# A change to a kernel

A Trainium2 kernel in raw Bass. Each change is traced through the code before it is run; then its result is given, and at the end why.

## The inputs

From the reference program:

~~~python
D_MODEL = 1024
BATCH = 1
SEQ = 256
DEPTH = 1
HEAD_DIM = 64
N_HEADS = D_MODEL // HEAD_DIM
N_HEADS_SB = N_HEADS // 2
N_HEADS_DIL = N_HEADS - N_HEADS_SB
D_SB = N_HEADS_SB * HEAD_DIM
D_DIL = N_HEADS_DIL * HEAD_DIM
DIL_PATTERNS = ((128, 1), (512, 4), (2048, 16))
BLOCK = 128
N_BUCKETS = 32
MAX_DISTANCE = 2048
N_EXPERTS = 16
N_GROUPS = 4
EXPERTS_PER_GROUP = N_EXPERTS // N_GROUPS
TOP_K = 2
D_FF_EXPERT = 1024
ALPHA = (2.0 * DEPTH) ** 0.25
BETA = (8.0 * DEPTH) ** -0.25
LN_EPS = 1e-5
NEG_INF = -1e30
CTX_LEN = 256
GRID_W = 64
N_RET_HEADS = 4
RET_QK_DIM = 256
RET_V_DIM = 512
RET_CHUNK = 128
N_MLA_HEADS = 8
MLA_Q_RANK = 384
MLA_KV_RANK = 256
MLA_QK_NOPE = 128
MLA_QK_ROPE = 64
MLA_V_DIM = 128
Q_BLOCK = 128
N_EXPERTS_2 = 32
TOP_K_2 = 4
D_FF_EXPERT_2 = D_MODEL
SWIGLU_LIMIT = 7.0
SWIGLU_ALPHA = 1.702
MOE_BLOCK = 128
ROPE_BASE = 10000.0
EPS = 1e-6
_drawn_inputs = setup_inputs
def setup_inputs(seed=0):
    out = dict(first_inputs(seed))
    for name, value in second_inputs(seed + 1).items():
        if name != "x":
            out[name + "_2"] = value
    return out
def setup_inputs(seed=0):
    import zlib
    import numpy as np
    out = dict(_drawn_inputs(seed))
    spreads = {}
    factors = {'b_router': 5.929,
     'norm1_g_2': 7.927,
     'norm2_g_2': 3.806,
     'ada_b_2': 3.651,
     'mla_q_norm_g_2': 8.0,
     'mla_w_uq_2': 3.077,
     'mla_kv_norm_g_2': 8.0,
     'router_b_2': 6.555,
     'exp_b_gu_2': 22.782,
     'exp_b_down_2': 64.0,
     'final_norm_g_2': 8.149}
    for name, (base, spread) in spreads.items():
        noise = np.random.default_rng([zlib.crc32(name.encode()), seed]).standard_normal(out[name].shape)
        drawn = base * np.exp(spread * noise) if base else spread * noise
        out[name] = __import__('jax').numpy.asarray(drawn.astype(out[name].dtype))
    for name, factor in factors.items():
        out[name] = (out[name] * factor).astype(out[name].dtype)
    return out
~~~

## The kernel

This version passes the check below. Parts that the changes do not touch are left out, as marked.

~~~python
import math
from contextlib import ExitStack
import numpy as np
import concourse.bass as bass
from concourse import mybir
F32 = mybir.dt.float32
I32 = mybir.dt.int32
ALU = mybir.AluOpType
ACT = mybir.ActivationFunctionType
AX_X = mybir.AxisListType.X
P = 128
T = 256
TC = T // P
D = 1024
KC = D // P
HD = 64
HEADS = 8
SLOTS = 6
SLOT = 4096
BUF = 2048
CAP = 64
FF = 1024
# ... lines 23 to 31 left out
MH, QR, KVR, NOPE, ROPE, MV = 8, 384, 256, 128, 64, 128
LIMIT, SWIGLU = 7.0, 1.702
# ... lines 34 to 41 left out
VEC = {}
_row = 0
for _name, _rows in (("g_sb", 4), ("g_dil", 4), ("n1g", 8), ("n2g", 8), ("qng", 3), ("kvg", 2), ("c", 8),
                     ("cctx", 8), ("ada_b", 48)):
# ... lines 46 to 48 left out
def shape_constants():
# ... lines 50 to 75 left out
    def rope(half):
        freq = f(10000.0) ** (-np.arange(half, dtype=f) / f(half))
        ang = pos.astype(f)[:, :, None] * freq
        cos = np.cos(ang).transpose(1, 0, 2).reshape(TC, P, 2, 1, half)
        sin = np.sin(ang).transpose(1, 0, 2).reshape(TC, P, 2, half)
        cos = np.broadcast_to(cos, (TC, P, 2, 2, half))
# ... lines 82 to 84 left out
    where, at = {}, 0
    for name, a in parts.items():
        where[name] = (at, at + a.shape[1])
        at += a.shape[1]
    return np.ascontiguousarray(np.concatenate([np.asarray(a, f) for a in parts.values()], axis=1)), where
CONSTS, CAT = shape_constants()
def two_block_kernel(nc, a, consts, bias_rows, out):
    with ExitStack() as ctx:
        def sb(name, cols, dt=F32):
            return ctx.enter_context(nc.sbuf_tensor(name, [P, cols], dt))
        sems = {}
        def S(name):
            if name not in sems:
                sems[name] = ctx.enter_context(nc.semaphore(name))
            return sems[name]
# ... lines 100 to 103 left out
        ring = sb("ring", SLOTS * SLOT)
# ... lines 105 to 108 left out
        rw1 = sb("rw1", KC * 32)
        rw2 = sb("rw2", KC * 32)
# ... lines 111 to 125 left out
        banks = [ctx.enter_context(nc.psum_tensor(f"bank{i}", [P, 512], F32)) for i in range(8)]
        def C(name, rows=P):
            lo, hi = CAT[name]
            return cst[0:rows, lo:hi]
        def B(i, cols=BUF, at=0):
            return pool[:, i * BUF + at:i * BUF + at + cols]
        def slot(phase, n):
            at = (FIRST_SLOT[phase] + n) % SLOTS
            return ring[:, at * SLOT:(at + 1) * SLOT]
        bias8, lagf, lagb, krT = misc[:, 0:384], misc[:, 0:384], misc[:, 384:768], misc[:, 0:512]
        vrows = junk[:, 0:P]
        silc = junk[:, T:2 * T].rearrange("p (k v) -> p k v", k=KC)
        ident, ones, before, suffix, flip = C("ident"), C("ones"), C("before"), C("suffix"), C("flip")
        x_rows = B(0).rearrange("p (t d) -> p t d", t=TC)
        xT = B(1).rearrange("p (k t) -> p k t", k=KC)
# ... lines 141 to 144 left out
        y_rows = B(6).rearrange("p (t d) -> p t d", t=TC)
        yT = B(7).rearrange("p (k t) -> p k t", k=KC)
        ada_rows = B(1, 1536)
        SBW = 768
        sb_work = pool[:, 8 * BUF:11 * BUF].rearrange("p (b w c) -> p b w c", b=2, w=4)
        dl_p = B(8, 768).rearrange("p (b c) -> p b c", b=2)
        dl_pT = B(8, 768, 768).rearrange("p (b c) -> p b c", b=2)
# ... lines 152 to 163 stand in the diff
        ctx_rows = B(3).rearrange("p (t d) -> p t d", t=TC)
        xn_rows = B(8).rearrange("p (t d) -> p t d", t=TC)
        latT = B(1).rearrange("p (k t) -> p k t", k=KC)
        ctxT = B(2).rearrange("p (k t) -> p k t", k=KC)
        rq_rows = B(3).rearrange("p (t d) -> p t d", t=TC)
        rk_rows = B(9).rearrange("p (t d) -> p t d", t=TC)
        rqT = B(4).rearrange("p (c t) -> p c t", c=8)
# ... lines 171 to 194 left out
        mergedT = B(2).rearrange("p (k t) -> p k t", k=KC)
# ... lines 196 to 199 left out
        h2T = B(5).rearrange("p (k t) -> p k t", k=KC)
# ... lines 201 to 203 left out
        def cols(w, at, n):
            return w[:, at:at + n].rearrange("(k p) f -> p k f", p=P)
        def rows4(w, u):
            return w[u * 512:(u + 1) * 512, :].rearrange("(k p) f -> p k f", p=P)
        def part(phase, n, k, f):
            return slot(phase, n)[:, 0:k * f].rearrange("p (k f) -> p k f", k=k)
# ... lines 210 to 215 left out
        def unit_b(name, src, k, f):
            UB[name] = len(units_b)
            units_b.append((src, k, f))
# ... lines 219 to 231 left out
            unit_b(("br", u), rows4(a["w_branch_ret_2"][0], u), 4, 1024)
        for u in range(2):
            unit_b(("uq", u), cols(a["mla_w_uq_2"][0], 768 * u, 768), 3, 768)
        unit_b("ukv", cols(a["mla_w_ukv_2"][0], 0, 2048), 2, 2048)
        for u in range(2):
            unit_b(("bm", u), rows4(a["w_branch_mla_2"][0], u), 4, 1024)
        for u in range(2):
# ... lines 239 to 249 stand in the diff
            return B(5) if m == "m1" else B(6)
        def rt_logits(m):
            return scratch_of(m)[:, 1024:1024 + TC * MOE[m][0]]
        def route_parts(m):
            E, NB = MOE[m]
            at = 0
            got = []
            for rows, n in ((P, 2 * E), (P, 2 * E), (P, 2 * E), (E, 1), (E, T), (E, T), (E, NB), (E, NB)):
                got.append(scratch_of(m)[0:rows, at:at + n])
                at += n
            return got
        tiles, uses, turn = {}, [0] * 8, [0]
        def open_tile(pe, name, bank=None, among=8):
# ... lines 263 to 269 left out
            return banks[bank]
        def filled(ins, name):
            ins.then_inc(S(f"bank_full{tiles[name][0]}"), 1)
        def tile(eng, name):
            bank, use = tiles[name]
            eng.wait_ge(S(f"bank_full{bank}"), use + 1)
            return banks[bank]
        unit_done, counted = {}, {"a": 0, "b": 0}
        def multiplied(phase, n, by):
            if by in tiles:
                unit_done[phase, n] = (S(f"bank_full{tiles[by][0]}"), tiles[by][1] + 1)
            else:
                counted[phase] += 1
                by.then_inc(S(f"{phase}_used"), 1)
                unit_done[phase, n] = (S(f"{phase}_used"), counted[phase])
# ... lines 285 to 288 left out
        def _(pe):
            mm = nc.tensor.matmul
            tp = nc.tensor.transpose
            def landed(phase, n):
                pe.wait_ge(S(f"{phase}_full{n % SLOTS}"), 16 * (n // SLOTS + 1))
            def transposes(name, src, pairs, among=8, first=0, at=None):
                for cp in range(first, first + pairs):
                    ps = open_tile(pe, (name, cp), bank=None if at is None else at[cp - first], among=among)
                    for c in range(2):
                        for t in range(TC):
                            i = tp(ps[:, c * T + t * P:c * T + t * P + P],
                                   src[:, t, (2 * cp + c) * P:(2 * cp + c + 1) * P], ident)
                    filled(i, (name, cp))
            def by_columns(name, phase, n, w, src, among=8, last=True):
                landed(phase, n)
                for mp_ in range(2):
                    ps = open_tile(pe, (name, mp_), among=among)
                    for m in range(2):
                        for k in range(KC):
                            i = mm(ps[:, m * T:(m + 1) * T], w[:, k, (2 * mp_ + m) * P:(2 * mp_ + m + 1) * P],
                                   src[:, k, :], start=(k == 0), stop=(k == KC - 1))
# ... lines 310 to 312 left out
            def by_rows(names, phase, n, w, srcs, width, among=8, last=True):
                landed(phase, n)
                for name, (src, t) in zip(names, srcs):
                    ps = open_tile(pe, name, among=among)
                    for k in range(w.shape[1]):
                        i = mm(ps[:, 0:width], src[:, k, t * P:(t + 1) * P], w[:, k, 0:width],
# ... lines 319 to 322 left out
            def down_proj(name, phase, n0, units, srcT, among=8, before_last=None):
                ps = {(t, f): open_tile(pe, (name, t, f), among=among) for t in range(TC) for f in range(2)}
                for u in range(units):
# ... lines 326 to 328 left out
                    w = part(phase, n0 + u, 4, 1024)
                    for k in range(4):
                        kk = 4 * u + k
# ... lines 332 to 391 left out
            def sb_suffix(p):
                pe.wait_ge(S("sb_softplus"), p + 1)
                for j, h in enumerate((2 * p, 2 * p + 1)):
                    sp = sb_work[:, p % 2, 2, j * 384:(j + 1) * 384]
# ... lines 396 to 427 left out
            def dl_logits(h):
                lo = HD * (h % 2)
# ... lines 430 to 469 left out
            def dilated_half():
                pe.wait_ge(*stage("y_ready"))
                transposes("yT", y_rows, 2, first=2, at=(4, 6))
# ... lines 473 to 478 left out
            def router(m, srcT, ready, n, w):
                E, _ = MOE[m]
# ... lines 481 to 483 left out
                for k in range(KC):
# ... lines 485 to 487 left out
                pe.wait_ge(S("route_out"), 1 if m == "m1" else 2)
# ... lines 489 to 492 left out
            def start_sums(m):
                for t in range(TC):
                    for f in range(2):
                        Y = open_tile(pe, (m, "Y", t, f), bank=4 + 2 * t + f)
                        if m == "m1":
                            mm(Y[:, :], y_slot[0:CAP, 0:P], y_slot[0:CAP, :], start=True, stop=False, skip_group_check=True)
# ... lines 499 to 502 left out
            def block_table(m):
                E, NB = MOE[m]
# ... lines 505 to 515 left out
                for t in range(TC):
                    tp(ps[0:E, t * P:(t + 1) * P], posm[:, t * E:(t + 1) * E], ident)
                    i = tp(ps[0:E, T + t * P:T + (t + 1) * P], gate[:, t * E:(t + 1) * E], ident)
# ... lines 519 to 535 left out
                if m == "m2":
                    pe.wait_ge(S("ld_moe_bias"), 32)
                    start_sums(m)
            def moe(m, src):
                XG, G, U, DN = banks[0:4]
                Y = {(t, f): banks[4 + 2 * t + f] for t in range(TC) for f in range(2)}
                for b in range(4):
                    pe.wait_ge(S(f"bank_free{b}"), uses[b])
# ... lines 544 to 557 stand in the diff
                        for f in range(2):
# ... lines 559 to 571 stand in the diff
                            i = mm(Y[t, f][:, :], put[half[f], t * P:(t + 1) * P], y_slot[half[f], :],
                                   start=False, stop=last, skip_group_check=True)
                            if last:
# ... lines 575 to 599 stand in the diff
                    pe.wait_ge(S(f"{m}_pick"), i + 2)
                    gather()
                    pe.wait_ge(S(f"{m}_hid"), i + 2)
# ... lines 603 to 608 stand in the diff
                    pe.wait_ge(S(f"{m}_hidT"), i + 1)
                    for j in (4, 5):
                        pe.wait_ge(full[j], 16 * i + 16)
                        product(DN, hid_chunks, j)
                    pe.wait_ge(S(f"{m}_pick_g"), i + 1)
                    pe.wait_ge(S(f"{m}_xgT"), i + 2)
                    for t in range(TC):
                        ins = tp(XG[:, t * P:(t + 1) * P], pick_g[:, t, :, :], ident)
# ... lines 617 to 621 left out
            router("m1", xT, "x1T_ready", 4, rw1)
            pe.wait_ge(S("sums_zero"), 1)
            start_sums("m1")
            block_table("m1")
            moe("m1", x_rows)
            pe.wait_ge(S("ctxT_ready"), 8)
            for u in range(2):
                n = UB["rk", u]
                by_columns(("kc", u), "b", n, part("b", n, KC, 512), ctxT, last=False)
# ... lines 631 to 633 left out
            for kind in ("rk", "rq"):
                for u in range(2):
                    n = UB[kind, u]
                    by_rows([(kind, u, t) for t in range(TC)], "b", n, part("b", n, KC, 512), [(latT, t) for t in range(TC)],
# ... lines 638 to 645 left out
            for h in range(RH):
                n = UB["rv", h]
                by_rows([("rv", h, j) for j in range(4)], "b", n, part("b", n, KC, RV), both, RV)
                for jp in range(2):
                    ps = open_tile(pe, ("S", h, jp))
                    for j in range(2):
                        for c in range(2):
                            at = (2 * jp + j) * P
                            i = mm(ps[:, j * T:(j + 1) * T], rkT[:, 2 * h + c, at:at + P], rqT[:, 2 * h + c, :],
# ... lines 655 to 657 left out
                by_rows([("rg", h, t) for t in range(TC)], "b", n, part("b", n, KC, RV), [(latT, t) for t in range(TC)], RV)
# ... lines 659 to 665 left out
            for u in range(2):
                n = UB["gr", u]
                by_rows([("gr", u, t) for t in range(TC)], "b", n, part("b", n, KC, 512), [(latT, t) for t in range(TC)], 512)
            n = UB["cq"]
            by_rows([("cq", t) for t in range(TC)], "b", n, part("b", n, KC, QR), [(latT, t) for t in range(TC)], QR)
            n = UB["ck"]
            by_rows([("ck", j) for j in range(4)], "b", n, part("b", n, KC, CKR), both, CKR)
            for u in range(2):
                n = UB["gm", u]
                by_rows([("gm", u, t) for t in range(TC)], "b", n, part("b", n, KC, 512), [(latT, t) for t in range(TC)], 512)
            pe.wait_ge(S("cqn_ready"), 2)
            for name, cs in ((("cqT", 0), (0, 1)), (("cqT", 1), (2,))):
                ps = open_tile(pe, name)
                for c in cs:
                    for t in range(TC):
                        i = tp(ps[:, (c % 2) * T + t * P:(c % 2) * T + (t + 1) * P], cqn[:, t, c * P:(c + 1) * P], ident)
                filled(i, name)
            pe.wait_ge(S("ckn_ready"), 4)
            for c in range(2):
                ps = open_tile(pe, ("ckT", c))
                for j in range(4):
                    i = tp(ps[:, j * P:(j + 1) * P], ckn[:, j, c * P:(c + 1) * P], ident)
# ... lines 688 to 739 left out
            for pp in range(2):
                ps = open_tile(pe, ("qrT", pp))
                for m in range(2):
                    for t in range(TC):
                        c = (2 * pp + m) * P
                        i = tp(ps[:, m * T + t * P:m * T + (t + 1) * P], qr_rows[:, t, c:c + P], ident)
# ... lines 746 to 751 left out
            def mla_logits(p):
# ... lines 753 to 756 left out
                for e in range(2):
                    half = slice(e * ROPE, (e + 1) * ROPE)
                    filled(mm(ps[e][:, :], qrT[half, hp, t * P:(t + 1) * P], krT[half, :], start=False, stop=True),
                           ("s", 2 * p + e))
            def mla_turn(j):
                pe.wait_ge(S("mla_probs"), j + 1)
                ps = open_tile(pe, ("mpT", j))
                for c in range(4):
                    i = tp(ps[:, c * P:(c + 1) * P], mp[:, j % 2, c * P:(c + 1) * P], ident)
# ... lines 766 to 799 left out
            router("m2", h2T, "h2T_ready", 8, rw2)
            for t in range(TC):
                for f in range(2):
                    ps = open_tile(pe, ("h2r", t, f), bank=4 + 2 * t + f)
                    for c in range(4):
                        i = tp(ps[:, c * P:(c + 1) * P], h2T[:, 4 * f + c, t * P:(t + 1) * P], ident)
                    filled(i, ("h2r", t, f))
            block_table("m2")
            moe("m2", h2_rows)
        @block.sync
        def _(sp):
            def stream(phase, units, free):
                for n, (src, k, f) in enumerate(units):
                    if n >= SLOTS:
                        sp.wait_ge(*unit_done[phase, n - SLOTS])
                    elif free:
                        sp.wait_ge(*free[n])
                    sp.dma_start(part(phase, n, k, f), src).then_inc(S(f"{phase}_full{n % SLOTS}"), 16)
                    if phase == "a" and n == 1:
                        sp.dma_start(cst[:, P:], consts[:, P:]).then_inc(S("ld_const"), 16)
            def experts(m, before_, units):
# ... lines 821 to 835 stand in the diff
            stream("b", units_b, experts("m1", "a", units_a))
            experts("m2", "b", units_b)
            for t in range(TC):
                sp.wait_ge(*stage(("out_half", "out_ready")[t]))
                sp.dma_start(out[0, t * P:(t + 1) * P, :], y_rows2[:, t, :]).then_inc(S("stored"), 16)
            sp.wait_ge(S("stored"), 16 * TC)
        @block.gpsimd
        def _(pool_eng):
            def load(dst, src, sem):
                pool_eng.dma_start(dst, src).then_inc(S(sem), 16)
# ... lines 846 to 867 left out
            for name, v in rows.items():
                lo, hi = VEC[name]
                load(vrows[lo:hi, :], v.rearrange("(k p) -> k p", p=P), "ld_vec")
            load(rw1[:, :].rearrange("p (k e) -> p k e", k=KC)[:, :, 0:E1], a["w_router"].rearrange("(k p) e -> p k e", p=P), "ld_router")
            load(rw2[:, :].rearrange("p (k e) -> p k e", k=KC), a["router_w_2"][0].rearrange("(k p) e -> p k e", p=P),
# ... lines 873 to 880 left out
            shifted = bass.AP(bias_rows.tensor, 0, [[1, P], [384, HEADS], [1, 256]])
# ... lines 882 to 899 left out
        def _(act):
            af = nc.scalar.activation
# ... lines 902 to 906 left out
            def evac(dst, name, view, sem, scale=1.0, func=ACT.Copy):
                ps = tile(act, name)
                freed(af(dst, view(ps), func, scale=scale), name)
                act.wait_ge(S(f"bank_free{tiles[name][0]}"), tiles[name][1] + 1)
                act.nop().then_inc(S(sem), 1)
            def pairs(dst, cp):
                return dst[:, 2 * cp:2 * cp + 2, :]
# ... lines 914 to 917 left out
            for kind, dst in (("q_sb", qk_sb[0]), ("k_sb", qk_sb[1]), ("q_dl", qk_dl[0]), ("k_dl", qk_dl[1])):
                if kind == "q_dl":
                    act.wait_ge(*stage("vec_ready"))
                    act.wait_ge(S("root_set"), 3)
                    lo = VEC["c"][0]
                    af(silc[:, :, 0:2].rearrange("p k v -> p v k"), vecT[:, lo:lo + 2 * KC].rearrange("p (v k) -> p v k", v=2),
                       ACT.Silu).then_inc(stage("silc_ready")[0], 1)
                for mp_ in range(2):
                    evac(pairs(dst, mp_), (kind, mp_), two, "qk_ready", HD ** -0.5 if kind[0] == "q" else 1.0)
            def sb_log(p):
# ... lines 928 to 931 left out
                link(af(e, zm, ACT.Abs))
                link(af(e, e, ACT.Exp, scale=-1.0))
                af(e, e, ACT.Ln, bias=1.0).then_inc(S("sb_log"), 1)
            def sb_exp(p):
# ... lines 936 to 938 left out
                af(sb_work[:, p % 2, 3, :], sb_work[:, p % 2, 0, :], ACT.Exp).then_inc(S("sb_weights"), 1)
# ... lines 940 to 950 left out
            for h in range(HEADS):
# ... lines 952 to 959 left out
                af(dl_p[:, h % 2, 0:256], ps[:, 0:256], ACT.Exp, bias=nmx[:, h, 0:1],
                   accum_out=den[:, h, 0:1]).then_inc(S("dl_exp"), 1)
                af(dl_p[:, h % 2, 256:384], ps[:, 256:384], ACT.Exp, bias=nmx[:, h, 1:2],
# ... lines 963 to 967 left out
            for t in range(TC):
                i = af(B(2, 1024, 1024 * t), ctx_rows[:, t, :], ACT.Square, accum_out=ss[:, t:t + 1])
            i.then_inc(stage("ctx_ss")[0], 1)
            act.wait_ge(*stage("mod_ready"))
            for cp in range(4):
                ps = tile(act, ("cT", cp))
                for c in range(2):
                    k = 2 * cp + c
                    i = af(ctxT[:, k, :], ps[:, c * T:(c + 1) * T], ACT.Identity, scale=sc1[:, 2 * k + 1:2 * k + 2],
# ... lines 977 to 979 left out
                freed(act.nop(), ("cT", cp))
            for cp in range(4):
                evac(pairs(xT, cp), ("x1T", cp), two, "x1T_ready")
            def gates_exp(m):
                evac(lgT, (m, "lgT"), lambda ps: ps[:, 0:T], "route_out")
                act.wait_ge(*stage(f"{m}_shifted"))
# ... lines 986 to 1004 stand in the diff
            moe("m1")
            act.wait_ge(*stage("x2_ready"))
            for t in range(TC):
                i = af(B(3, 1024, 1024 * t), x_rows[:, t, :], ACT.Square, accum_out=ss[:, 2 + t:3 + t])
            i.then_inc(stage("x2_ss")[0], 1)
            act.wait_ge(S("ld_router"), 16 * 6)
            link(af(lg[:, 8:16], decay[:, :], ACT.Abs))
            link(af(lg[:, 8:16], lg[:, 8:16], ACT.Exp, scale=-1.0))
            af(lg[:, 8:16], lg[:, 8:16], ACT.Ln, bias=1.0).then_inc(stage("decay_log")[0], 1)
            def ret_decay(h):
# ... lines 1015 to 1019 left out
                for j in range(2):
# ... lines 1021 to 1023 left out
                    af(dec[:, j, :], lag, ACT.Exp, scale=lg[:, h:h + 1], bias=lg[:, 16 + h:17 + h])
                    af(dec2[:, j, :], lag, ACT.Exp, scale=lg[:, 28 + h:29 + h], bias=lg[:, 20 + h:21 + h])
                    af(dec[:, 2 + j, :], lagf[:, span], ACT.Exp, scale=lg[:, h:h + 1])
                    i = af(dec2[:, 2 + j, :], lagb[:, span], ACT.Exp, scale=lg[:, 4 + h:5 + h])
# ... lines 1028 to 1037 left out
            for h in range(RH):
# ... lines 1039 to 1044 left out
                for t in range(TC):
                    ps = tile(act, ("ro", h, t))
                    af(junk[:, :], ps[:, :], ACT.Square, accum_out=rss[:, 2 * h + t:2 * h + t + 1]).then_inc(S("ret_ss"), 1)
# ... lines 1048 to 1054 left out
            for t in range(TC):
                ps = tile(act, ("cq", t))
                af(junk[:, 0:QR], ps[:, 0:QR], ACT.Square, accum_out=mss[:, t:t + 1]).then_inc(S("mla_ss"), 1)
                act.wait_ge(S("mla_ss"), t + 1)
            for j in range(4):
                ps = tile(act, ("ck", j))
                af(junk[:, 0:KVR], ps[:, 0:KVR], ACT.Square, accum_out=mss[:, 2 + j:3 + j]).then_inc(S("mla_ss"), 1)
# ... lines 1062 to 1076 left out
            def mla_exp(j):
                ps = tile(act, ("s", j))
                act.wait_ge(S("mla_max"), j + 1)
                freed(af(mp[:, j % 2, :], ps[:, :], ACT.Exp, scale=scale, bias=mnm[:, j:j + 1],
# ... lines 1081 to 1119 left out
        def _(dve):
            v = nc.vector
            tt, ts, stt = v.tensor_tensor, v.tensor_scalar, v.scalar_tensor_tensor
# ... lines 1123 to 1134 left out
            def rsqrt(x, scale, eps, meanwhile=None):
                chain_root[0] += 1
                r = root[:, 0:x.shape[1]]
                ts(r, x, scale, eps, ALU.mult, ALU.add).then_inc(S("root_asked"), 1)
# ... lines 1139 to 1169 left out
            def sb_softplus(p):
                dve.wait_ge(S("sb_log"), p + 1)
                w = sb_work[:, p % 2]
                stt(w[:, 2, :], w[:, 0, :], 0.0, w[:, 1, :], ALU.max, ALU.add).then_inc(S("sb_softplus"), 1)
# ... lines 1174 to 1307 left out
            def largest(sel3, L3, n, scratch):
                E = L3.shape[2]
# ... lines 1310 to 1314 left out
                for r in range(n):
# ... lines 1316 to 1323 left out
                    if r + 1 < n:
                        link(stt(left, to, -3e38, left, ALU.mult, ALU.add))
            def choose(m, bias, scratch):
                E, NB = MOE[m]
# ... lines 1328 to 1333 left out
                link(tt(L3, ps[:, 0:TC * E].rearrange("p (t e) -> p t e", t=TC),
                        bias.unsqueeze(1).to_broadcast([P, TC, E]), ALU.add))
                freed(dve.nop(), (m, "logits"))
                if m == "m2":
# ... lines 1338 to 1341 left out
                if m == "m1":
                    link(v.tensor_reduce(mx, L3, AX_X, ALU.add))
                    link(v.reciprocal(mx, mx))
                    link(tt(L3, L3, bcast(mx, E), ALU.mult))
                    G = E // GRP
                    Lg = L.rearrange("p (g e) -> p g e", e=GRP)
                    sg = sel.rearrange("p (g e) -> p g e", e=GRP)
                    gs = stat[:, 0:TC * G]
                    gr = stat[:, 8:8 + TC * G]
                    ranks(sg, Lg, TC * G, GRP, scratch)
                    link(ts(sel, sel, float(TOP1), None, ALU.is_lt))
                    link(tt(gate, L, sel, ALU.mult))
                    link(v.tensor_reduce(gs, gate.rearrange("p (g e) -> p g e", e=GRP), AX_X, ALU.add))
                    ranks(gr.rearrange("p (t g) -> p t g", t=TC), gs.rearrange("p (t g) -> p t g", t=TC), TC, G, scratch)
                    link(ts(gr, gr, 1.0, None, ALU.is_lt))
                    link(tt(sg, sg, bcast(gr, GRP), ALU.mult))
                link(tt(gate, L, sel, ALU.mult))
                link(v.tensor_reduce(mx, gate3, AX_X, ALU.add))
                link(v.reciprocal(mx, mx))
                mark(tt(gate3, gate3, bcast(mx, E), ALU.mult), f"{m}_chosen")
            def block_table(m):
                E, NB = MOE[m]
                sel, gate, posm, nb, selT, gateT, bsel, rnd = route_parts(m)
                ps = tile(dve, (m, "pos"))
                link(stt(posm, sel, 1e6, ps[:, 0:2 * E], ALU.mult, ALU.add))
                freed(dve.nop(), (m, "pos"))
                link(ts(posm, posm, -1e6, None, ALU.add))
# ... lines 1369 to 1372 left out
                link(ts(nb, C("pidx", E), 0.0, None, ALU.is_equal))
                link(stt(nb, cnt, 0.0, nb, ALU.is_gt, ALU.max))
                for r in range(1, T // CAP):
                    link(stt(nb, cnt, float(CAP * r), nb, ALU.is_gt, ALU.add))
# ... lines 1377 to 1384 left out
                link(tt(last, first, nb, ALU.add))
                row = C("iota", E)[:, 0:NB]
                link(ts(rnd, row, first, None, ALU.is_ge))
                link(stt(bsel, row, last, rnd, ALU.is_lt, ALU.mult))
                link(ts(rnd, row, first, -float(CAP), ALU.subtract, ALU.mult))
                mark(tt(rnd, rnd, bsel, ALU.mult), f"{m}_laid")
                for name, dst in (("posb", posb), ("gateb", gateb)):
                    ps = tile(dve, (m, name))
                    link(v.tensor_copy(dst[:, 0:TC * NB], ps[:, 0:TC * NB]))
# ... lines 1394 to 1399 left out
                freed(dve.nop(), (m, "experts"))
                mark(dve.nop(), f"{m}_table")
            def moe(m):
                E, NB = MOE[m]
                XG, G, U, DN = banks[0:4]
                n = dve.value_load(table[0:1, NB2:NB2 + 1], min_val=1, max_val=NB - 1)
# ... lines 1406 to 1417 stand in the diff
                v.memset(put, 0.0).then_inc(S(f"{m}_put"), 1)
                v.memset(y_slot, 0.0).then_inc(S(f"{m}_y_slot"), 1)
                dve.nop().then_inc(S(f"{m}_hid"), 1)
                if m == "m2":
                    dve.wait_ge(S("h2r_ready"), 2 * TC)
                picks(0)
                if m == "m2":
                    expert(0)
# ... lines 1426 to 1432 stand in the diff
                        ins = ts(pick_g[:, t, :, :], row.unsqueeze(1).to_broadcast([P, 2, CAP]), pos3[:, t, bass.ds(i, 1)],
                                 gat3[:, t, bass.ds(i, 1)], ALU.is_equal, ALU.mult)
                    ins.then_inc(S(f"{m}_pick_g"), 1)
                    if m == "m2":
                        dve.wait_ge(S("m2_biased"), i + 1)
# ... lines 1438 to 1458 stand in the diff
            choose("m1", rb1[:, :], pool[:, 7 * BUF:9 * BUF])
            block_table("m1")
            moe("m1")
            for t in range(TC):
                for f in range(2):
                    ps = tile(dve, ("m1", "Y", t, f))
                    xs = x_rows[:, t, f * 512:(f + 1) * 512]
                    link(stt(xs, xs, ALPHA, ps[:, :], ALU.mult, ALU.add))
                    freed(dve.nop(), ("m1", "Y", t, f))
# ... lines 1468 to 1470 left out
            for t in range(TC):
                link(ts(xn_rows[:, t, :], x_rows[:, t, :], ss[:, 2 + t:3 + t], None, ALU.mult))
            mark(dve.nop(), "xn_ready")
            for cp in range(4):
                ps = tile(dve, ("lT", cp))
                for c in range(2):
                    k = 2 * cp + c
                    mark(ts(latT[:, k, :], ps[:, c * T:(c + 1) * T], sc1[:, 2 * k:2 * k + 1], mod[:, 2 * k:2 * k + 1],
                            ALU.mult, ALU.add), "latT_ready")
                freed(dve.nop(), ("lT", cp))
            dve.wait_ge(*stage("decay_log"))
            link(stt(lg[:, 0:8], decay[:, :], 0.0, lg[:, 8:16], ALU.min, ALU.subtract))
            link(ts(lg[:, 16:24], lg[:, 0:8], float(T), None, ALU.mult))
            link(ts(lg[:, 24:32], lg[:, 0:8], -1.0, None, ALU.mult))
            link(ts(lagf[:, :], C("lag"), 0.0, None, ALU.max))
            link(ts(lagb[:, :], C("lag"), -1.0, 0.0, ALU.mult, ALU.max))
            mark(dve.nop(), "lag_ready")
            def rope(dst, z, heads, f, cos, sin, tmp):
                w = 4 * f
                d4, z4, t4 = (x.rearrange("p (a t f) -> p a t f", t=2, f=f) for x in (dst, z, tmp))
                link(tt(dst.rearrange("p (h w) -> p h w", w=w), z.rearrange("p (h w) -> p h w", w=w),
# ... lines 1492 to 1496 left out
                link(tt(d4[:, :, 1, :], d4[:, :, 1, :], t4[:, :, 1, :], ALU.add))
            rcos = C("rcos").rearrange("p (t w) -> p t w", t=TC)
            rsin = C("rsin").rearrange("p (t h f) -> p t h f", t=TC, h=2)
            for kind, dst in (("rk", rk_rows), ("rq", rq_rows)):
                for u in range(2):
                    for t in range(TC):
                        ps = tile(dve, (kind, u, t))
                        rope(dst[:, t, u * 512:(u + 1) * 512], ps[:, :], 2, 64, rcos[:, t, :], rsin[:, t], rope_tmp)
# ... lines 1505 to 1507 left out
            for h in range(RH):
                dve.wait_ge(S("ret_decays"), h + 1)
                link(tt(dec[:, 0:2, :], dec[:, 0:2, :], dec2[:, 0:2, :], ALU.add))
                link(tt(dec[:, 2:4, :], dec[:, 2:4, :], dec2[:, 2:4, :], ALU.mult))
                for jp in range(2):
                    ps = tile(dve, ("S", h, jp))
# ... lines 1514 to 1518 left out
                for t in range(TC):
                    ps = tile(dve, ("ro", h, t))
                    r = ret[:, t, h * RV:(h + 1) * RV]
                    mark(stt(r, ps[:, :], rss[:, 2 * h + t:2 * h + t + 1], r, ALU.mult, ALU.mult), "ret_out")
# ... lines 1523 to 1530 left out
            for t in range(TC):
                ps = tile(dve, ("cq", t))
                mark(ts(cqn[:, t, :], ps[:, 0:QR], mss[:, t:t + 1], None, ALU.mult), "cqn_ready")
                freed(dve.nop(), ("cq", t))
            for j in range(4):
                ps = tile(dve, ("ck", j))
                mark(ts(ckn[:, j, :], ps[:, 0:KVR], mss[:, 2 + j:3 + j], None, ALU.mult), "ckn_ready")
# ... lines 1538 to 1633 left out
                    ps = tile(dve, ("m2", "Y", t, f))
# ... lines 1635 to 1663 left out
~~~

## The check

Each version is built for the chip and then run in the instruction-level simulator with its race detector on. The run must end, and the outputs must be finite and agree with the reference within bounds. A version can fail by a data race, a semaphore race, a deadlock, NaN or inf, wrong values, a read of memory that it has not written, or a refusal by the build. The simulator fills memory that was never written with NaN and refuses most reads of bytes that still belong to an earlier tile.

## Change 1, to the kernel above

~~~diff
--- before.py
+++ after.py
@@ -152,12 +152,13 @@
         ln1 = B(9).rearrange("p (w d) -> p w d", w=2)
         ln2 = B(10).rearrange("p (w d) -> p w d", w=2)
         y_rows2 = B(2).rearrange("p (t d) -> p t d", t=TC)
-        xgT = B(3, 512).rearrange("p (k s) -> p k s", k=KC)
+        xgT = B(3, 512)
         hidT = B(3, 512, 512)
         act_g = B(3, 512, 1024)
         pick = B(3, 128, 1536).rearrange("p (t s) -> p t s", t=TC)
         pick_g = B(3, 256, 1664).rearrange("p (t f s) -> p t f s", t=TC, f=2)
         y_slot, hid, up_1, gate_1 = (B(4, 512, 512 * i) for i in range(4))
+        xg_rows = B(5, 512)
         put = junk[:, 0:T]
         lgT = junk[:, 0:T]
         this_expert = junk[0:E2, T:T + CAP]
@@ -239,11 +240,13 @@
             unit_b(("wo", u), rows4(a["w_out_2"][0], u), 4, 1024)
         def moe_units(m, e):
             if m == "m1":
-                cut = [(w, 0) for w in (a["w_gate"][0], a["w_up"][0], a["w_down"][0])]
+                cut = [(w, 512, i) for w in (a["w_gate"][0], a["w_up"][0], a["w_down"][0]) for i in range(2)]
             else:
-                cut = [(a["exp_w_gu_2"][0], 0), (a["exp_w_gu_2"][0], FF), (a["exp_w_down_2"][0], 0)]
-            return [w[bass.ds(e, 1), 512 * i:512 * i + 512, lo:lo + 1024].rearrange("o (k p) f -> p (o k) f", p=P)
-                    for w, lo in cut for i in range(2)]
+                cut = [(a["exp_w_gu_2"][0], 256, i) for i in range(4)]
+                cut += [(a["exp_w_down_2"][0], 512, i) for i in range(2)]
+            return [w[bass.ds(e, 1), n * i:n * i + n, :].rearrange("o (p k) f -> p (o k) f", p=P) for w, n, i in cut]
+        def moe_slot(m, j):
+            return part(m, j, 2, 2048) if m == "m2" and j < 4 else part(m, j, 4, 1024)
         MOE = {"m1": (E1, NB1), "m2": (E2, NB2)}
         FIRST_SLOT = {"a": 0, "m1": len(units_a), "b": len(units_a), "m2": len(units_a) + len(units_b)}
         def scratch_of(m):
@@ -544,14 +547,16 @@
                 pe.wait_ge(*stage(f"{m}_table"))
                 n = pe.value_load(table[0:1, NB2:NB2 + 1], min_val=1, max_val=MOE[m][1] - 1)
                 full = [S(f"{m}_full{j}") for j in range(SLOTS)]
-                free = [S(f"{m}_free{j}") for j in range(SLOTS)]
-                weights = [part(m, j, 4, 1024) for j in range(SLOTS)]
+                weights = [moe_slot(m, j) for j in range(SLOTS)]
                 half = [slice(f * CAP, (f + 1) * CAP) for f in range(2)]
                 def gather():
-                    for k in range(KC):
-                        for t in range(TC):
-                            i = mm(XG[:, k * CAP:(k + 1) * CAP], src[:, t, k * P:(k + 1) * P], pick[:, t, :],
-                                   start=(t == 0), stop=(t == TC - 1))
+                    for t in range(TC):
+                        for f in range(2):
+                            i = mm(XG[half[f], :], pick[:, t, :], src[:, t, f * 512:(f + 1) * 512], start=(t == 0), stop=(t == TC - 1))
+                    i.then_inc(S(f"{m}_rowed"), 1)
+                def turn_gathered():
+                    for c in range(4):
+                        i = tp(XG[:, c * P:(c + 1) * P], xg_rows[:, c * P:(c + 1) * P], ident)
                     i.then_inc(S(f"{m}_gathered"), 1)
                 def biases():
                     for w, dst in ((0, G), (1, U)):
@@ -559,13 +564,21 @@
                             at = w * FF + f * 512
                             i = mm(dst[half[f], :], this_expert, bgu_rows[:, at:at + 512], start=True, stop=False)
                     i.then_inc(S(f"{m}_biased"), 1)
-                def product(dst, chunks, j, biased=False):
+                def product(dst, chunks, j):
                     for k in range(4):
                         kk = 4 * (j % 2) + k
                         for f in range(2):
                             i = mm(dst[half[f], :], chunks[kk], weights[j][:, k, f * 512:(f + 1) * 512],
-                                   start=(kk == 0 and not biased), stop=(kk == KC - 1))
-                    i.then_inc(free[j], 1)
+                                   start=(kk == 0), stop=(kk == KC - 1))
+                    i.then_inc(S(f"{m}_used"), 1)
+                def both_products(chunks, j):
+                    for w, dst in ((0, G), (1, U)):
+                        for k in range(2):
+                            for f in range(2):
+                                at = w * FF + f * 512
+                                i = mm(dst[half[f], :], chunks[2 * j + k], weights[j][:, k, at:at + 512],
+                                       start=False, stop=(j == 3 and k == 1))
+                    i.then_inc(S(f"{m}_used"), 1)
                 def scatter(last=False):
                     for t in range(TC):
                         for f in range(2):
@@ -575,25 +588,26 @@
                                 filled(i, (m, "Y", t, f))
                     if not last:
                         i.then_inc(S(f"{m}_scattered"), 1)
-                token_chunks = [xgT[:, k, :] for k in range(KC)]
-                hid_chunks = [hidT[:, c * P + f * CAP:c * P + (f + 1) * CAP] for f in range(2) for c in range(4)]
+                token_chunks, hid_chunks = ([w[:, c * P + f * CAP:c * P + (f + 1) * CAP] for f in range(2) for c in range(4)]
+                                            for w in (xgT, hidT))
                 biased = m == "m2"
-                for j in range(SLOTS):
-                    pe.nop().then_inc(free[j], 1)
+                pe.nop().then_inc(S(f"{m}_used"), SLOTS)
                 pe.nop().then_inc(S(f"{m}_put_ps"), 1)
                 pe.wait_ge(S(f"{m}_pick"), 1)
                 gather()
                 if biased:
                     pe.wait_ge(S("m2_expert"), 1)
                     biases()
+                pe.wait_ge(S(f"{m}_rows"), 1)
+                turn_gathered()
                 with pe.Fori(0, n) as i:
                     pe.wait_ge(S(f"{m}_xgT"), i + 1)
-                    for j in (0, 1):
+                    for j in range(4):
                         pe.wait_ge(full[j], 16 * i + 16)
-                        product(G, token_chunks, j, biased)
-                    for j in (2, 3):
-                        pe.wait_ge(full[j], 16 * i + 16)
-                        product(U, token_chunks, j, biased)
+                        if biased:
+                            both_products(token_chunks, j)
+                        else:
+                            product((G, U)[j // 2], token_chunks, j)
                     pe.wait_ge(S(f"{m}_y_slot"), i + 1)
                     pe.wait_ge(S(f"{m}_put"), i + 1)
                     scatter()
@@ -603,6 +617,8 @@
                     for c in range(4):
                         ins = tp(DN[:, c * P:(c + 1) * P], hid[:, c * P:(c + 1) * P], ident)
                     ins.then_inc(S(f"{m}_turned"), 1)
+                    pe.wait_ge(S(f"{m}_rows"), i + 2)
+                    turn_gathered()
                     if biased:
                         pe.wait_ge(S("m2_expert"), i + 2)
                         biases()
@@ -821,15 +837,15 @@
                 E, NB = MOE[m]
                 for j, src in enumerate(moe_units(m, 0)):
                     sp.wait_ge(*unit_done[before_, len(units) - SLOTS + j])
-                    sp.dma_start(part(m, j, 4, 1024), src).then_inc(S(f"{m}_full{j}"), 16)
+                    sp.dma_start(moe_slot(m, j), src).then_inc(S(f"{m}_full{j}"), 16)
                 sp.wait_ge(*stage(f"{m}_table"))
                 n = sp.value_load(table[0:1, NB2:NB2 + 1], min_val=1, max_val=NB - 1)
                 with sp.Fori(1, n) as i:
                     e = sp.value_load(table[0:1, bass.ds(i, 1)], min_val=0, max_val=E - 1)
                     for j, src in enumerate(moe_units(m, e)):
-                        sp.wait_ge(S(f"{m}_free{j}"), i + 1)
-                        sp.dma_start(part(m, j, 4, 1024), src).then_inc(S(f"{m}_full{j}"), 16)
-                return [(S(f"{m}_free{j}"), n + 1) for j in range(SLOTS)]
+                        sp.wait_ge(S(f"{m}_used"), SLOTS * i + j + 1)
+                        sp.dma_start(moe_slot(m, j), src).then_inc(S(f"{m}_full{j}"), 16)
+                return [(S(f"{m}_used"), SLOTS * n + j + 1) for j in range(SLOTS)]
             sp.dma_start(cst[:, 0:P], consts[:, 0:P]).then_inc(S("ld_ident"), 16)
             sp.dma_start(x_rows, a["x"][0].rearrange("(t p) d -> p t d", p=P)).then_inc(S("ld_x"), 16)
             stream("a", units_a, None)
@@ -986,19 +1002,30 @@
                 L = rt_logits(m)
                 af(L, L, ACT.Exp).then_inc(stage(f"{m}_exp")[0], 1)
             def moe(m):
-                _, G, _, DN = banks[0:4]
+                XG, G, _, DN = banks[0:4]
+                if m == "m1":
+                    lined, natural = (w.rearrange(o, c=4) for w, o in ((xg_rows, "p (c q) -> p q c"), (XG[:, :], "p (q c) -> p q c")))
+                else:
+                    lined, natural = (w.rearrange(o, j=2, c=2) for w, o in ((xg_rows, "p (j c q) -> p j q c"),
+                                                                            (XG[:, :], "p (j q c) -> p j q c")))
+                def rows_out():
+                    af(lined, natural, ACT.Copy).then_inc(S(f"{m}_rows"), 1)
                 act.wait_ge(*stage(f"{m}_table"))
                 n = act.value_load(table[0:1, NB2:NB2 + 1], min_val=1, max_val=MOE[m][1] - 1)
+                act.wait_ge(S(f"{m}_rowed"), 1)
+                rows_out()
                 with act.Fori(0, n) as i:
                     if m == "m1":
-                        act.wait_ge(S(f"{m}_free1"), i + 2)
+                        act.wait_ge(S(f"{m}_used"), SLOTS * i + 8)
                         act.wait_ge(S(f"{m}_hid"), i + 1)
                         af(act_g, G[:, :], ACT.Silu).then_inc(S(f"{m}_act"), 1)
                     else:
                         act.wait_ge(S(f"{m}_gate"), i + 1)
                         act.wait_ge(S(f"{m}_hid"), i + 1)
                         af(act_g, gate_1, ACT.Sigmoid, scale=SWIGLU).then_inc(S(f"{m}_act"), 1)
-                    act.wait_ge(S(f"{m}_free5"), i + 2)
+                    act.wait_ge(S(f"{m}_rowed"), i + 2)
+                    rows_out()
+                    act.wait_ge(S(f"{m}_used"), SLOTS * i + 12)
                     act.wait_ge(S(f"{m}_scattered"), i + 1)
                     act.activation(y_slot, DN[:, :], ACT.Copy).then_inc(S(f"{m}_y_slot"), 1)
             gates_exp("m1")
@@ -1406,12 +1433,15 @@
                 pos3 = posb[:, 0:TC * NB].rearrange("p (t b) -> p t b", t=TC)
                 gat3 = gateb[:, 0:TC * NB].rearrange("p (t b) -> p t b", t=TC)
                 row = C("iota")[:, 0:CAP]
+                hid_lined = hid.rearrange("p (c q) -> p q c", c=4)
+                def natural(w):
+                    return w.rearrange("p (q c) -> p q c", c=4)
                 def picks(i):
                     for t in range(TC):
                         ins = ts(pick[:, t, :], row, pos3[:, t, bass.ds(i, 1)], None, ALU.is_equal)
                     ins.then_inc(S(f"{m}_pick"), 1)
                 def gathered():
-                    v.tensor_copy(xgT, XG[:, :].rearrange("p (k s) -> p k s", k=KC)).then_inc(S(f"{m}_xgT"), 1)
+                    v.tensor_copy(xgT, XG[:, :]).then_inc(S(f"{m}_xgT"), 1)
                 def expert(i):
                     bsel = route_parts(m)[6]
                     v.tensor_copy(this_expert, bsel[:, bass.ds(i, 1)].to_broadcast([E2, CAP])).then_inc(S("m2_expert"), 1)
@@ -1426,7 +1456,7 @@
                 dve.wait_ge(S(f"{m}_gathered"), 1)
                 gathered()
                 with dve.Fori(0, n) as i:
-                    dve.wait_ge(S(f"{m}_gathered"), i + 1)
+                    dve.wait_ge(S(f"{m}_rowed"), i + 1)
                     picks(i + 1)
                     dve.wait_ge(S(f"{m}_put_ps"), i + 1)
                     for t in range(TC):
@@ -1438,21 +1468,20 @@
                         expert(i + 1)
                     if m == "m1":
                         dve.wait_ge(S(f"{m}_act"), i + 1)
-                        dve.wait_ge(S(f"{m}_free3"), i + 2)
-                        tt(hid, act_g, U[:, :], ALU.mult).then_inc(S(f"{m}_hid"), 1)
+                        dve.wait_ge(S(f"{m}_used"), SLOTS * i + 10)
+                        tt(hid_lined, natural(act_g), natural(U[:, :]), ALU.mult).then_inc(S(f"{m}_hid"), 1)
                     else:
-                        dve.wait_ge(S(f"{m}_free1"), i + 2)
-                        ts(gate_1, G[:, :], LIMIT, None, ALU.min).then_inc(S(f"{m}_gate"), 1)
-                        dve.wait_ge(S(f"{m}_act"), i + 1)
+                        dve.wait_ge(S("m2_used"), SLOTS * i + 10)
+                        ts(gate_1, G[:, :], LIMIT, None, ALU.min).then_inc(S("m2_gate"), 1)
+                        ts(up_1, U[:, :], LIMIT, -LIMIT, ALU.min, ALU.max).then_inc(S("m2_halves"), 1)
+                        dve.wait_ge(S("m2_act"), i + 1)
                         tt(gate_1, gate_1, act_g, ALU.mult).then_inc(S("m2_halves"), 1)
-                        dve.wait_ge(S(f"{m}_free3"), i + 2)
-                        ts(up_1, U[:, :], LIMIT, -LIMIT, ALU.min, ALU.max).then_inc(S("m2_halves"), 1)
                         dve.wait_ge(S("m2_halves"), 2 * i + 2)
-                        stt(hid, up_1, 1.0, gate_1, ALU.add, ALU.mult).then_inc(S(f"{m}_hid"), 1)
+                        stt(hid_lined, natural(up_1), 1.0, natural(gate_1), ALU.add, ALU.mult).then_inc(S(f"{m}_hid"), 1)
+                    dve.wait_ge(S(f"{m}_turned"), i + 1)
+                    v.tensor_copy(hidT, DN[:, :]).then_inc(S(f"{m}_hidT"), 1)
                     dve.wait_ge(S(f"{m}_gathered"), i + 2)
                     gathered()
-                    dve.wait_ge(S(f"{m}_turned"), i + 1)
-                    v.tensor_copy(hidT, DN[:, :]).then_inc(S(f"{m}_hidT"), 1)
                     dve.wait_ge(S(f"{m}_put_ps"), i + 2)
                     v.tensor_copy(put, XG[:, 0:T]).then_inc(S(f"{m}_put"), 1)
             v.memset(y_slot, 0.0).then_inc(S("sums_zero"), 1)
~~~

### Trace

1. The diff, hunk by hunk.
 - Views: `xgT` becomes a flat `B(3, 512)`; new `xg_rows = B(5, 512)`.
 - `moe_units`/`moe_slot`: expert weights load as `(p k)` rows instead of `(k p)`. m2 gate/up loads are four units of 256 rows × 2048 columns.
 - PE: `gather` makes token rows in XG (bank 0) and increments `rowed`. New `turn_gathered` increments `gathered`. New `both_products`. `free{j}` is replaced by one `used`, seeded with 6.
 - SP: expert loads wait on `used`.
 - ACT: `rows_out` copies XG to `xg_rows` and increments `rows`; the waits are renumbered.
 - DVE: flat `gathered()`, `hid` written permuted, `rowed` before `picks(i + 1)`, gate/up order changed, `hidT` copied before `gathered()`.

2. m1 layout. Does a token chunk match its weight rows? The load `o (p k) f -> p (o k) f` with n=512 puts row 512i+4p+k on partition p, index k. `gather` leaves XG[f·64+s, col] = token s, feature 512f+col. `rows_out` sets xg_rows[:, c·128+q] = XG[:, 4q+c]. `turn_gathered` transposes block c, so xgT partition q, column c·128+f·64+s, holds feature 512f+4q+c. `token_chunks` lists f outer and c inner, so chunk 4f+c meets `kk = 4 * (j % 2) + k` with f=j%2 and c=k. At the last trip, kk=7, q=127, the feature is 512+508+3=1023 on both sides. It matches.

3. m2 layout. n=256 puts row 256j+2p+k on partition p. ACT's `p (j c q) -> p j q c` sets xg_rows[:, 256J+128c+q] = XG[:, 256J+2q+c]. Chunk 4f+2J+c therefore holds feature 512f+256J+2q+c. `chunks[2 * j + k]` with j=2f+J and k=c is the same index. Slot size is 2·2048=4096 = SLOT, and column `w * FF + f * 512` reaches 2048 at most. It matches.

4. Down projection. `hid_lined` sets hid[:, 128c+q] = product[:, 4q+c]. After the transpose, chunk 4f+c holds hidden feature 512f+4q+c, and both down matrices use n=512. G, U and `act_g` remain in natural column order, so the biases still land on their own columns.

5. PSUM groups. `gather` interleaves two groups in XG: t=0 with f=0,1 and `start=True`, then t=1 accumulating. Does the second start erase the first group's bits? Half 0 is quadrants 0–1 and half 1 quadrants 2–3. The Trainium skill's PSUM page says `first_mm` clears a bank only over the quadrants it writes, so the groups are independent. `both_products` uses `start=False` after `biases()` opened both halves of G and U; each ends at j=3, k=1. Every gather matmul writes 512 fp32 columns, one bank.

6. Counting `used`. The nop gives 6. In trip i the products bring it to 6i+7 through 6i+12.
 - ACT's m1 read of G waits 6i+8, after j=1. DVE's U waits 6i+10, after j=3. `y_slot` waits 6i+12, after j=5.
 - In m2 both G and U finish only at j=3, and DVE waits 6i+10 for both.
 - SP in trip i reloads slot j at 6i+j+1. For i=1, j=0 that is 7, the first product of trip 0; j=5 needs 12, its last.
 - The returned 6n+j+1 is product j of trip n-1.

 All increments come from PE, whose matmuls complete in program order per the skill's TensorE page, so no other increment can meet a wait early.

7. Is an increment of 6 on `pe.nop()` legal? The overview lists "compute semaphores by 1", while `then_inc` takes a count. No printed line shows a non-DMA increment above 1, and the Trainium skill does not say what the builder does with 6. The value needed is 6, and nothing waits on intermediate values, so the logic is right if it is accepted. This remains a small build risk.

8. Bank 0 through trip 0.
 - Before the loop: `pick` 1, gather gives `rowed` 1, ACT's `rows_out` gives `rows` 1, `turn_gathered` gives `gathered` 1, DVE's copy gives `xgT` 1.
 - Trip 0: PE waits `xgT` 1, multiplies, waits `y_slot` 1 and `put` 1, scatters, waits `pick` 2 and gathers again. XG is free then, since `xgT` 1 ended DVE's read.
 - PE then waits `hid` 2, turns hid, and waits `rows` 2. ACT, after its activation, waits `rowed` 2 and gives `rows` 2. `turn_gathered` writes XG only after that read ended.
 - The pick_g transposes wait `xgT` 2, after DVE's read. DVE's `put` copy waits `put_ps` 2, and the next gather lies behind `put` 2.

 Trip i repeats this with i added, and the last gather's counts are served by ACT's and DVE's own last trips. No two engines meet in bank 0.

9. Deadlock. Could ACT waiting `rowed` i+2 hold up `hid`? Its `act` increment comes before that wait. DVE waits `turned` i+1, copies `hidT`, then waits `gathered` i+2. PE issues `turned`, `turn_gathered`, then waits `hidT`. `turn_gathered` needs only `rows` i+2. In m2, PE's `m2_expert` i+2 is raised before DVE's `m2_used` wait. PE reaches j=5 without needing `y_slot` i+2. The chain closes.

10. Reuse of SBUF.
 - `pick`: `picks(i + 1)` waits `rowed` i+1, incremented by the last reader.
 - `xg_rows`: ACT rewrites it after `rowed` i+2, which follows the previous `turn_gathered` on PE.
 - `xgT` is rewritten after `gathered` i+2, issued after trip i's products. `hidT` is rewritten after `turned` i+1, issued after trip i-1's down products.
 - `hid` is rewritten after DVE's wait on `turned` i. `act_g` is rewritten after `hid` i+1.
 - m2 `gate_1`: the multiply waits `m2_act`, behind `m2_gate`. `hid` waits both `m2_halves`. `biases()` rewrites G and U after `hid` i+2.

11. Is `B(5, 512)` free? For m1 it is `scratch_of`, holding sel, gate, posm and more. Those reads end before `m1_table`, and ACT waits that and `rowed`; `expert()` reads bsel only in m2, from B(6). For m2 `h2T` is B(5); its last printed reads are the router and the h2r transposes, before `moe("m2", h2_rows)` on PE, so `rowed` 1 orders them. The placements of `h2_rows` and `bgu_rows` are left out. All 128×512 words of `xg_rows` are written before the first transpose.

12. Operands. ACT reads PSUM and writes SBUF with at most three free dimensions. DVE's permuted operands are [P,128,4] with one PSUM input. The `(p k)` view leaves each partition's k·f elements contiguous in DRAM. Semaphores shrink: twelve `free` names go, six come.

13. Weighing. Layouts, counts and bank order all close. The riskiest new access is ACT's write of `xg_rows` over `h2T`/m1 scratch, closed by `act.wait_ge(S(f"{m}_rowed"), 1)`. The residues are the +6 increment and unseen placements in B(5). The forecast is a pass.

Verdict before the run: it passes the check (chance of passing: 86 in 100).

### Result

The version passed the check. It also gave the right result on a Trainium2 chip.

## Why change 1 passed

A near version was refused by the build:

~~~text
negative_wait: it waits on a semaphore against a negative constant, or a register that may be negative, for which a chip waits for ever: leave such a wait out: ['SP_tmp_2444', 'SP_tmp_2448', 'SP_tmp_2452', 'SP_tmp_2456', 'SP_tmp_2460']
~~~

From that version to this one:

~~~diff
--- before.py
+++ after.py
@@ -592,4 +592,5 @@
                                             for w in (xgT, hidT))
                 biased = m == "m2"
+                pe.nop().then_inc(S(f"{m}_used"), SLOTS)
                 pe.nop().then_inc(S(f"{m}_put_ps"), 1)
                 pe.wait_ge(S(f"{m}_pick"), 1)
@@ -843,7 +844,7 @@
                     e = sp.value_load(table[0:1, bass.ds(i, 1)], min_val=0, max_val=E - 1)
                     for j, src in enumerate(moe_units(m, e)):
-                        sp.wait_ge(S(f"{m}_used"), SLOTS * i - SLOTS + j + 1)
+                        sp.wait_ge(S(f"{m}_used"), SLOTS * i + j + 1)
                         sp.dma_start(moe_slot(m, j), src).then_inc(S(f"{m}_full{j}"), 16)
-                return [(S(f"{m}_used"), SLOTS * n - SLOTS + j + 1) for j in range(SLOTS)]
+                return [(S(f"{m}_used"), SLOTS * n + j + 1) for j in range(SLOTS)]
             sp.dma_start(cst[:, 0:P], consts[:, 0:P]).then_inc(S("ld_ident"), 16)
             sp.dma_start(x_rows, a["x"][0].rearrange("(t p) d -> p t d", p=P)).then_inc(S("ld_x"), 16)
@@ -1016,5 +1017,5 @@
                 with act.Fori(0, n) as i:
                     if m == "m1":
-                        act.wait_ge(S(f"{m}_used"), SLOTS * i + 2)
+                        act.wait_ge(S(f"{m}_used"), SLOTS * i + 8)
                         act.wait_ge(S(f"{m}_hid"), i + 1)
                         af(act_g, G[:, :], ACT.Silu).then_inc(S(f"{m}_act"), 1)
@@ -1025,5 +1026,5 @@
                     act.wait_ge(S(f"{m}_rowed"), i + 2)
                     rows_out()
-                    act.wait_ge(S(f"{m}_used"), SLOTS * i + 6)
+                    act.wait_ge(S(f"{m}_used"), SLOTS * i + 12)
                     act.wait_ge(S(f"{m}_scattered"), i + 1)
                     act.activation(y_slot, DN[:, :], ACT.Copy).then_inc(S(f"{m}_y_slot"), 1)
@@ -1468,8 +1469,8 @@
                     if m == "m1":
                         dve.wait_ge(S(f"{m}_act"), i + 1)
-                        dve.wait_ge(S(f"{m}_used"), SLOTS * i + 4)
+                        dve.wait_ge(S(f"{m}_used"), SLOTS * i + 10)
                         tt(hid_lined, natural(act_g), natural(U[:, :]), ALU.mult).then_inc(S(f"{m}_hid"), 1)
                     else:
-                        dve.wait_ge(S("m2_used"), SLOTS * i + 4)
+                        dve.wait_ge(S("m2_used"), SLOTS * i + 10)
                         ts(gate_1, G[:, :], LIMIT, None, ALU.min).then_inc(S("m2_gate"), 1)
                         ts(up_1, U[:, :], LIMIT, -LIMIT, ALU.min, ALU.max).then_inc(S("m2_halves"), 1)
~~~

The change replaces the per-slot `free{j}` semaphores with one `used`, which makes the constant term of each wait depend on its seed. `pe.nop().then_inc(S(f"{m}_used"), SLOTS)` puts 6 in before any product. Product j of trip i then leaves 6i+7+j, and SP can wait `SLOTS * i + j + 1`, whose terms are all non-negative.

The near version lacked that seed and waited `SLOTS * i - SLOTS + j + 1`, and returned `SLOTS * n - SLOTS + j + 1`. Its constant terms are -5, -4, -3, -2, -1 and 0 for j = 0 to 5. Five are negative, and the message names five SP registers, so likely j = 0 to 4. It does not say whether they belong to the loop or to the returned waits. The actual values are at least 1, since `sp.Fori(1, n)` starts at 1 and n has `min_val=1`; the refusal was likely because the build could not prove it.

The rule comes from the message: no wait on a register that may be negative. The other waits moved by 6 to match: ACT from +2 to +8 and +6 to +12, DVE from +4 to +10. The feature permutation also agrees on both operands of each product.

The trace in hindsight. The forecast was right. Step 6 decided it: its counts, 6i+7 to 6i+12 for the products, and 7 and 12 for the reloads at i=1, recount correctly. Steps 2 to 4 settle the permutations and step 8 the order in bank 0. The result settles the doubt of step 7: the increment of 6 on `pe.nop()` is accepted, and it is what let the waits avoid a negative term. The trace treated that seed only as a build risk and did not see that its absence would be refused. Step 11 rested partly on left-out lines, the placements of `h2_rows` and `bgu_rows`; the check and the chip run showed no harm.

To carry over. When per-slot semaphores are merged into one counter, recount every wait against the seed, and check that no wait formed from a register, a loop counter or a loaded trip count, carries a negative constant, even where its real values stay positive.
